# A change to a kernel

A Trainium2 kernel in Tile for eight cores. Each change is traced through the code before it is run; then its result is given, and at the end why.

## The reference

~~~python
import jax, jax.numpy as jnp
from jax import lax
import numpy as np
D_MODEL = 1024
BATCH = 1
SEQ = 512
DEPTH = 1
CHUNK = 64
ROPE_THETA = 10000.0
RMS_EPS = 1e-6
NEG_INF = -1e30
A_HEADS = 8
A_HEAD_DIM = 64
A_WIDTH = A_HEADS * A_HEAD_DIM
IDX_HEADS = 8
IDX_DIM = 64
IDX_ROPE_DIM = 32
TOPK_MAX = 256
SPARSE_Q_BLOCK = 32
B_HEADS = 8
B_NOPE_DIM = 64
B_ROPE_DIM = 32
B_QK_DIM = B_NOPE_DIM + B_ROPE_DIM
B_V_DIM = 64
B_WIDTH = B_HEADS * B_V_DIM
Q_LORA = 384
KV_LORA = 256
DENSE_Q_BLOCK = 128
D_MIX = A_WIDTH + B_WIDTH
IN_SPLITS = (A_WIDTH, A_WIDTH, A_WIDTH, A_WIDTH, IDX_HEADS * IDX_DIM, IDX_DIM, IDX_HEADS,
             Q_LORA, KV_LORA, B_ROPE_DIM, B_WIDTH)
D_IN = 4 * A_WIDTH + IDX_HEADS * IDX_DIM + IDX_DIM + IDX_HEADS + Q_LORA + KV_LORA + B_ROPE_DIM + B_WIDTH
kernel_name = "hybrid_dsa_mla_parallel_heads"
def rms_norm(x, g):
    xf = x.astype(jnp.float32)
    y = xf * lax.rsqrt(jnp.mean(xf * xf, axis=-1, keepdims=True) + RMS_EPS)
    return (y * g.astype(jnp.float32)).astype(x.dtype)
def rope(x, pos):
    d = x.shape[-1]
    half = d // 2
    freqs = jnp.power(ROPE_THETA, -jnp.arange(half, dtype=jnp.float32) * 2.0 / d)
    ang = pos.astype(jnp.float32)[:, None] * freqs[None, :]
    cos = jnp.cos(ang)[None, :, None, :]
    sin = jnp.sin(ang)[None, :, None, :]
    xf = x.astype(jnp.float32)
    x1, x2 = xf[..., :half], xf[..., half:]
    return jnp.concatenate([x1 * cos - x2 * sin, x2 * cos + x1 * sin], axis=-1).astype(x.dtype)
def chunk_limit(pos):
    return (pos // CHUNK + 1) * CHUNK
def indexer_sparse_attention(q, k, v, q_idx, k_idx, w_idx, pos):
    B, S, H, dh = q.shape
    topk = min(TOPK_MAX, S // 4)
    nblk = S // SPARSE_Q_BLOCK
    key_pos = jnp.arange(S, dtype=jnp.int32)
    idx_scale = (IDX_DIM * IDX_HEADS) ** -0.5
    att_scale = dh ** -0.5
    def to_blocks(a):
        return jnp.moveaxis(a.reshape(B, nblk, SPARSE_Q_BLOCK, *a.shape[2:]), 1, 0)
    def block(args):
        qb, qib, wb, pb = args
        limit = chunk_limit(pb)
        rel = jax.nn.relu(jnp.einsum('bqhd,bsd->bqhs', qib, k_idx).astype(jnp.float32))
        score = jnp.einsum('bqhs,bqh->bqs', rel, wb.astype(jnp.float32)) * idx_scale
        admissible = key_pos[None, :] < limit[:, None]
        score = jnp.where(admissible[None], score, NEG_INF)
        _, sel = lax.top_k(score, topk)
        valid = sel < limit[None, :, None]
        k_sel = jax.vmap(lambda kb, ib: kb[ib])(k, sel)
        v_sel = jax.vmap(lambda vb, ib: vb[ib])(v, sel)
        logits = jnp.einsum('bqhd,bqkhd->bhqk', qb, k_sel).astype(jnp.float32) * att_scale
        logits = jnp.where(valid[:, None], logits, NEG_INF)
        p = jax.nn.softmax(logits, axis=-1).astype(v.dtype)
        return jnp.einsum('bhqk,bqkhd->bqhd', p, v_sel)
    out = lax.map(block, (to_blocks(q), to_blocks(q_idx), to_blocks(w_idx),
                          pos.reshape(nblk, SPARSE_Q_BLOCK)))
    return jnp.moveaxis(out, 0, 1).reshape(B, S, H, dh)
def chunk_causal_attention(q, k, v, pos):
    B, S, H, dq = q.shape
    dv = v.shape[-1]
    nblk = S // DENSE_Q_BLOCK
    scale = dq ** -0.5
    def block(args):
        qb, pb = args
        logits = jnp.einsum('bqhd,bshd->bhqs', qb, k).astype(jnp.float32) * scale
        mask = pos[None, :] < chunk_limit(pb)[:, None]
        logits = jnp.where(mask[None, None], logits, NEG_INF)
        p = jax.nn.softmax(logits, axis=-1).astype(v.dtype)
        return jnp.einsum('bhqs,bshd->bqhd', p, v)
    qbl = jnp.moveaxis(q.reshape(B, nblk, DENSE_Q_BLOCK, H, dq), 1, 0)
    out = lax.map(block, (qbl, pos.reshape(nblk, DENSE_Q_BLOCK)))
    return jnp.moveaxis(out, 0, 1).reshape(B, S, H, dv)
def setup_float32(seed: int = 0) -> dict:
    key = jax.random.key(0)
    ks = jax.random.split(key, 12)
    f32 = jnp.float32
    def gain(k, n):
        return 1.0 + 0.02 * jax.random.normal(k, (DEPTH, n), f32)
    x = jax.random.normal(ks[0], (BATCH, SEQ, D_MODEL), f32)
    norm_gain = gain(ks[1], D_MODEL)
    w_in = jax.random.normal(ks[2], (DEPTH, D_MODEL, D_IN), f32) * D_MODEL ** -0.5
    a_q_norm = gain(ks[3], A_HEAD_DIM)
    a_k_norm = gain(ks[4], A_HEAD_DIM)
    b_q_latent_norm = gain(ks[5], Q_LORA)
    b_kv_latent_norm = gain(ks[6], KV_LORA)
    w_uq = jax.random.normal(ks[7], (DEPTH, Q_LORA, B_HEADS * B_QK_DIM), f32) * Q_LORA ** -0.5
    w_ukv = jax.random.normal(ks[8], (DEPTH, KV_LORA, B_HEADS * (B_NOPE_DIM + B_V_DIM)), f32) * KV_LORA ** -0.5
    b_q_norm = gain(ks[9], B_QK_DIM)
    b_k_norm = gain(ks[10], B_QK_DIM)
    w_out = jax.random.normal(ks[11], (DEPTH, D_MIX, D_MODEL), f32) * D_MIX ** -0.5
    return {"x": x, "norm_gain": norm_gain, "w_in": w_in, "a_q_norm": a_q_norm,
            "a_k_norm": a_k_norm, "b_q_latent_norm": b_q_latent_norm,
            "b_kv_latent_norm": b_kv_latent_norm, "w_uq": w_uq, "w_ukv": w_ukv,
            "b_q_norm": b_q_norm, "b_k_norm": b_k_norm, "w_out": w_out}
def reference_float32(x, norm_gain, w_in, a_q_norm, a_k_norm, b_q_latent_norm, b_kv_latent_norm,
              w_uq, w_ukv, b_q_norm, b_k_norm, w_out):
    B, S, _ = x.shape
    pos = jnp.arange(S, dtype=jnp.int32)
    offsets = [int(o) for o in np.cumsum(IN_SPLITS)[:-1]]
    h = x
    for l in range(DEPTH):
        xn = rms_norm(h, norm_gain[l])
        proj = xn @ w_in[l]
        (q_a, k_a, v_a, g_a, q_i, k_i, w_i,
         c_q, c_kv, k_rope, g_b) = jnp.split(proj, offsets, axis=-1)
        q_a = rope(rms_norm(q_a.reshape(B, S, A_HEADS, A_HEAD_DIM), a_q_norm[l]), pos)
        k_a = rope(rms_norm(k_a.reshape(B, S, A_HEADS, A_HEAD_DIM), a_k_norm[l]), pos)
        v_a = v_a.reshape(B, S, A_HEADS, A_HEAD_DIM)
        q_i = q_i.reshape(B, S, IDX_HEADS, IDX_DIM)
        q_i = jnp.concatenate([rope(q_i[..., :IDX_ROPE_DIM], pos), q_i[..., IDX_ROPE_DIM:]], axis=-1)
        k_i = k_i[:, :, None, :]
        k_i = jnp.concatenate([rope(k_i[..., :IDX_ROPE_DIM], pos), k_i[..., IDX_ROPE_DIM:]], axis=-1)[:, :, 0, :]
        o_a = indexer_sparse_attention(q_a, k_a, v_a, q_i, k_i, w_i, pos)
        q_b = (rms_norm(c_q, b_q_latent_norm[l]) @ w_uq[l]).reshape(B, S, B_HEADS, B_QK_DIM)
        kv = (rms_norm(c_kv, b_kv_latent_norm[l]) @ w_ukv[l]).reshape(B, S, B_HEADS, B_NOPE_DIM + B_V_DIM)
        k_nope, v_b = kv[..., :B_NOPE_DIM], kv[..., B_NOPE_DIM:]
        k_rope_h = jnp.broadcast_to(k_rope[:, :, None, :], (B, S, B_HEADS, B_ROPE_DIM))
        k_b = jnp.concatenate([k_nope, k_rope_h], axis=-1)
        q_b = rms_norm(q_b, b_q_norm[l])
        k_b = rms_norm(k_b, b_k_norm[l])
        q_b = jnp.concatenate([q_b[..., :B_NOPE_DIM], rope(q_b[..., B_NOPE_DIM:], pos)], axis=-1)
        k_b = jnp.concatenate([k_b[..., :B_NOPE_DIM], rope(k_b[..., B_NOPE_DIM:], pos)], axis=-1)
        o_b = chunk_causal_attention(q_b, k_b, v_b, pos)
        mixed = jnp.concatenate([o_a.reshape(B, S, A_WIDTH) * jax.nn.silu(g_a),
                                 o_b.reshape(B, S, B_WIDTH) * jax.nn.silu(g_b)], axis=-1)
        h = h + mixed @ w_out[l]
    return h
_drawn_inputs = setup_float32
def setup_float32(seed=0):
    import zlib
    import numpy as np
    out = dict(_drawn_inputs(seed))
    spreads = {}
    factors = {'norm_gain': 6.317,
     'a_q_norm': 8.0,
     'a_k_norm': 8.0,
     'b_q_latent_norm': 8.0,
     'b_kv_latent_norm': 8.0,
     'b_q_norm': 8.0,
     'b_k_norm': 8.0}
    for name, (base, spread) in spreads.items():
        noise = np.random.default_rng([zlib.crc32(name.encode()), seed]).standard_normal(out[name].shape)
        drawn = base * np.exp(spread * noise) if base else spread * noise
        out[name] = __import__('jax').numpy.asarray(drawn.astype(out[name].dtype))
    for name, factor in factors.items():
        out[name] = (out[name] * factor).astype(out[name].dtype)
    return out
def setup_inputs():
    return {k: jnp.asarray(v).astype(jnp.bfloat16) for k, v in setup_float32(0).items()}
def reference(**inputs):
    out = reference_float32(**{k: v.astype(jnp.float32) for k, v in inputs.items()})
    return jax.tree.map(lambda v: v.astype(jnp.bfloat16), out)
~~~

## The kernel

This version passes the check below. Parts that the changes do not touch are left out, as marked.

~~~python
import numpy as np
from concourse import mybir
import concourse.bass as bass
BF = mybir.dt.bfloat16
F16 = mybir.dt.float16
F32 = mybir.dt.float32
ACT = mybir.ActivationFunctionType
ALU = mybir.AluOpType
AX = mybir.AxisListType
NEG = -1e30
ITERS = 3
HS = (0, 0, 1, 0, 0, 0, 1, 1)
HT = {5: 1, 6: 1, 7: 1, 8: 1, 9: 0}
HE = 1
DC = (1, 5, 6, 7)
def input_shard_spec():
    a = ("core_a", "core_b", "hbm")
    return {"w_uq": (None, None, a), "w_ukv": (None, None, a),
            "b_q_latent_norm": (None, a), "b_kv_latent_norm": (None, a)}
def _rope_tables():
    pos = np.arange(512, dtype=np.float32)
    def cs(d):
        h = d // 2
        fr = np.power(np.float32(10000.0), -np.arange(h, dtype=np.float32) * 2.0 / d).astype(np.float32)
        ang = (pos[:, None] * fr[None, :]).astype(np.float32)
        return np.cos(ang), np.sin(ang)
    def lay(a):
        return a.reshape(4, 128, -1).transpose(1, 0, 2).reshape(128, -1)
    ca, sa = cs(64)
    cb, sb = cs(32)
    return lay(np.concatenate([ca, -sa, sa], 1)), lay(np.concatenate([cb, -sb, sb], 1))
def _tables():
    def rows(c, d):
        r0 = 32 * ((c - 2) // 2) + 16 * d + 8 * (c % 2)
        return slice(r0, r0 + 8)
# ... lines 36 to 49 left out
    NT = 4 + 4 * ITERS + 4 * (ITERS - 1) + 1 + 4 + 8
# ... lines 51 to 53 left out
    tk = np.zeros((96, NT))
    sg = np.array([1, 1, -1, -1.0])
    for d in range(2):
        iv = np.arange(1, 5) + 4 * d
        for c in range(2, 8):
# ... lines 59 to 61 left out
            st = [(hi - lo) / 9 ** k for k in range(1, ITERS + 1)]
            row = list(sg * (lo + iv * st[0]))
            for k in range(ITERS):
                row += list(sg * st[k])
            for k in range(ITERS - 1):
                row += list(sg * iv * (st[k + 1] - st[k]))
            row += [8.002]
            row += [128, 128, 2 * 128 - 512, 2 * 128 - 512]
# ... lines 70 to 82 left out
def kernel(tc, ins, outs):
# ... lines 84 to 89 left out
    def const(name, arr, dt=F32):
        npdt = {F32: np.float32, BF: ml_dtypes.bfloat16, F16: np.float16}[dt]
        return nc.inline_tensor(np.ascontiguousarray(arr.astype(npdt)), name=name)
# ... lines 93 to 96 left out
    d_rid = const("c_rid", rid, BF)
    sp, ac, dve, pe, pl = nc.sync, nc.scalar, nc.vector, nc.tensor, nc.gpsimd
    ac.preload_act_table_set("natural_log_exp_and_others")
    pid = sp.partition_id()
    pidp = pl.partition_id()
    wv = w_in.rearrange("(p k) c -> p k c", k=8)
    with (
        tc.sbuf_pool(name="sb", bufs=1) as sb,
        tc.tile_pool(name="pst", bufs=2, space=bass.MemoryType.PSUM) as pst,
        tc.tile_pool(name="psm", bufs=2, space=bass.MemoryType.PSUM) as psm,
        tc.tile_pool(name="psx", bufs=1, space=bass.MemoryType.PSUM) as psx,
        tc.tile_pool(name="pss", bufs=3, space=bass.MemoryType.PSUM) as pss,
# ... lines 109 to 111 left out
    ):
        T = lambda name, shape, dt=F32: sb.tile(shape, dt, name=name)
        ev_q = [T(f"ev_q{j}", [128, 8, 16], F16) for j in range(3)]
        ev_c = T("ev_c", [100, 8, 512], F16)
        ev_s = T("ev_s", [16, 512], BF)
        ev_m = [T(f"ev_m{t}", [128, 128 * (t + 1)], BF) for t in range(1, 4)]
        ev_a = T("ev_a", [128, 4, 64], F16)
        ev_b = T("ev_b", [128, 4, 64], F16)
        ev_o = [T(f"ev_o{h}", [64, 8, 256], BF) for h in range(4)]
        pkt = T("pkt", [128, 500], BF)
        g8 = T("g8", [128, 8], BF)
        wi = T("wi", [128, 8, 136], BF)
        xs = T("xs", [128, 4, 1024], BF)
        pft = T("pft", [128, pf.shape[1]])
        sp.dma_start(out=pkt[:], in_=d_pk[:, :])
        ac.dma_start(out=wi[:, :, 64:136], in_=wv[:, :, 2560:2632])
        sp.dma_start(out=wi[:, :, 0:64], in_=wv[:, :, bass.ds(pid * 64 + 2048, 64)])
        ac.dma_start(out=g8[:], in_=ins["norm_gain"][0].rearrange("(p k) -> p k", k=8))
        for t in range(4):
            (ac if t < 2 else sp).dma_start(out=xs[:, t, :], in_=x[128 * t:128 * (t + 1), :])
        sp.dma_start(out=pft[:], in_=d_pf[:, :])
        wl = T("wl", [128, 8, 100], BF)
        pl.memset(wl[:, :, 48:64], 0.0)
        sp.dma_start(out=wl[:, :, 0:48], in_=wv[:, :, bass.ds(pid * 48 + 2632, 48)])
        sp.dma_start(out=wl[:, :, 64:96], in_=wv[:, :, bass.ds(pid * 32 + 3016, 32)])
        sp.dma_start(out=wl[:, :, 96:100], in_=wv[:, :, bass.ds(pid * 4 + 3272, 4)])
        gl = T("gl", [100, 1], BF)
        pl.memset(gl[:], 1.0)
        sp.dma_start(out=gl[0:48], in_=ins["b_q_latent_norm"][0].rearrange("(p o) -> p o", o=1))
        sp.dma_start(out=gl[64:96], in_=ins["b_kv_latent_norm"][0].rearrange("(p o) -> p o", o=1))
        wa = T("wa", [128, 8, 320], BF)
        for j, o in enumerate((0, 512, 1024, 1536, 3304)):
            sp.dma_start(out=wa[:, :, 64 * j:64 * j + 64], in_=wv[:, :, bass.ds(pid * 64 + o, 64)])
        gA = T("gA", [128, 128], BF)
        sp.dma_start(out=gA[:, 0:64], in_=ins["a_q_norm"][0:1, :].to_broadcast([128, 64]))
        sp.dma_start(out=gA[:, 64:128], in_=ins["a_k_norm"][0:1, :].to_broadcast([128, 64]))
        gBT = T("gBT", [64, 2], BF)
        sp.dma_start(out=gBT[:, 0:1], in_=ins["b_q_norm"][0:1, 0:64].rearrange("o p -> p o"))
        sp.dma_start(out=gBT[:, 1:2], in_=ins["b_k_norm"][0:1, 0:64].rearrange("o p -> p o"))
        gB = T("gB", [128, 2, 32], BF)
        sp.dma_start(out=gB[:, 0], in_=ins["b_q_norm"][0:1, 64:96].to_broadcast([128, 32]))
        sp.dma_start(out=gB[:, 1], in_=ins["b_k_norm"][0:1, 64:96].to_broadcast([128, 32]))
        tA = T("tA", [128, 4, 96])
        sp.dma_start(out=tA[:], in_=d_tabA.rearrange("p (t c) -> p t c", t=4))
        wc = T("wc", [48, 8, 96], BF)
        sp.dma_start(out=wc[:], in_=ins["w_uq"][0].rearrange("(r p) c -> p r c", r=8))
        wkv = T("wkv", [100, 8, 160], BF)
        pl.memset(wkv[64:100], 0.0)
        wuv = ins["w_ukv"][0].rearrange("(r p) c -> p r c", r=8)
        sp.dma_start(out=wkv[64:96, :, 0:64], in_=wuv[:, :, 0:64])
        sp.dma_start(out=wkv[64:96, :, 96:160], in_=wuv[:, :, 64:128])
        sp.dma_start(out=wkv[96:100, :, 64:96], in_=d_rid[:, :, :])
        cnt_ = T("cnt_", [96, 2, 512], BF)
        sp.dma_start(out=cnt_[:], in_=d_cn[:, :, :])
        wo = T("wo", [128, 2, 4, 1024], BF)
        wov = ins["w_out"][0].rearrange("(b h q f) c -> b h q f c", b=2, h=8, q=4)
        xr = T("xr", [128, 512], BF)
        for hf in range(2):
            sp.dma_start(out=xr[64 * hf:64 * hf + 64, :], in_=x[bass.ds(pid * 64, 64), 512 * hf:512 * hf + 512])
        dum = T("dum", [128, 512], BF)
        dve.memset(dum[:], 0.0)
        idb = pkt[:, 0:128]
        dmk = pkt[0:1, 128:384]
        ind = pkt[0:100, 384:386]
        ind2 = pkt[0:16, 386:388]
# ... lines 177 to 187 left out
        tDf = pft[0:96, o:o + 1]
        tgt = pft[0:96, o + 1:o + 5]
        iot = pft[0:96, o + 5:o + 13]
        E = mybir.EngineType
        with tc.collective(
            replica_groups=[list(range(8))],
            shared_outs=[*[e[:] for e in ev_q], ev_c[:], ev_s[:], *[e[:] for e in ev_m], ev_a[:], ev_b[:], *[e[:] for e in ev_o]],
            sems=10,
        ) as cc, tc.manual_schedule(engines={E.PE, E.Activation, E.DVE, E.Pool}):
            idf = T("idf", [128, 128], F16)
            wih = T("wih", [128, 8, 136], F16)
            wil = T("wil", [128, 8, 136], F16)
            wif = T("wif", [128, 2, 136])
# ... lines 201 to 211 left out
            def warm(n, w=512, tile=None):
                pw = tile if tile is not None or not n else psx.tile([128, 512], F32, name="i")
                for _ in range(n):
                    pe.matmul(pw[:, 0:w], dum[:, 0:128], dum[:, 0:w], start=True, stop=True)
            def lnexp(dst, src, scale, eps=1e-6):
                shp = list(src.shape)
                v = wk.tile(shp, F32, name="rs_" + "x".join(map(str, shp)))
                dve.tensor_scalar(out=v[:], in0=src, scalar1=scale, scalar2=eps, op0=ALU.mult, op1=ALU.add)
                ac.activation(v[:], v[:], ACT.Ln)
                ac.activation(dst, v[:], ACT.Exp, scale=-0.5)
            def xtr(t):
                xk = xs[:, t, :].rearrange("p (q k) -> p k q", k=8)
                for half in range(2):
                    ps = pst.tile([128, 4, 128], BF, name="tr")
                    for k in range(4):
                        pe.transpose(ps[:, k, :], xk[:, 4 * half + k, :], idb)
                    dst = xT[:, 4 * half:4 * half + 4, 128 * t:128 * t + 128]
                    if half and t:
                        ac.copy(dst, ps[:])
                    else:
                        dve.tensor_copy(dst, ps[:])
            def sqx(t):
                junk = wk.tile([128, 1024], BF, name="junk")
                if t < 3:
                    ac.activation(junk[:], xs[:, t, :], ACT.Square, accum_out=ssx[:, t:t + 1])
                else:
                    dve.scalar_tensor_tensor(out=junk[:], in0=xs[:, t, :], scalar=1.0, in1=xs[:, t, :],
                                             op0=ALU.mult, op1=ALU.mult, accum_out=ssx[:, t:t + 1])
            psi_box = []
            def psi_mm(t):
                if not psi_box:
                    psi_box.append(psx.tile([128, 4, 128], F32, name="i"))
                psi = psi_box[0]
                for k in range(8):
                    for n, w in enumerate((wih, wil)):
                        pe.matmul(psi[:, t, :], xT[:, k, 128 * t:128 * t + 128], w[:, k, 0:128],
                                  start=(k == 0 and n == 0), stop=(k == 7 and n == 1))
            def half_r(t):
                lnexp(r[:, t - 1:t + 1], ssx[:, t - 1:t + 1], 1.0 / 1024)
            def half_rope(t, fill=(), mid=()):
                psi = psi_box[0]
                s2 = slice(t - 1, t + 1)
                for u in (t - 1, t):
                    ac.mul(qk[:, u].rearrange("p q d -> p (q d)"), psi[:, u, :], r[:, u:u + 1])
# ... lines 256 to 270 left out
            def half_tr(t):
                psq = pst.tile([128, 2, 128], F16, name="tr")
# ... lines 273 to 278 left out
                psk = pst.tile([128, 2, 2, 128], F16, name="tr")
# ... lines 280 to 302 left out
            def pa_qk(t, ks=range(8)):
                if t == 0:
                    vps["qk"] = psm.tile([128, 4, 128], F32, name="mm")
                for k in ks:
                    pe.matmul(vps["qk"][:, t, :], xT[:, k, 128 * t:128 * t + 128], wah[:, k, 0:128],
                              start=(k == 0), stop=(k == 7))
            def pa_vg(t):
                if t % 2 == 0:
                    vps["vg", t // 2] = (psm, psx)[t // 2].tile([128, 2, 192], F32, name=("mm", "i")[t // 2])
                for k in range(8):
                    pe.matmul(vps["vg", t // 2][:, t % 2, :], xT[:, k, 128 * t:128 * t + 128], wah[:, k, 128:320],
                              start=(k == 0), stop=(k == 7))
            def vg_ev(t):
                ac.mul(vg[:, t, :], vps["vg", t // 2][:, t % 2, :], r[:, t:t + 1])
            def a_gain():
                ac.copy(pa[:], vps["qk"][:])
            def tab(q, C, S, t, g, gs, w):
                pl.tensor_tensor(out=C[:, :, q], in0=t[:, :, 0:w].unsqueeze(2).to_broadcast([128, 4, 2, w]),
                                 in1=g[:, q].unsqueeze(1).to_broadcast([128, 4, 2, w]), op=ALU.mult)
                pl.tensor_tensor(out=S[:, :, q], in0=t[:, :, w:3 * w].rearrange("p t (h d) -> p t h d", h=2),
                                 in1=gs[:, q].unsqueeze(1).to_broadcast([128, 4, 2, w]), op=ALU.mult)
            def b_tab():
                gv2 = gB[:].rearrange("p q (h d) -> p q h d", h=2)
                pl.tensor_scalar_mul(gB32[:, 0], gv2[:, 0], float(96.0 ** -0.5))
                pl.tensor_copy(gB32[:, 1], gv2[:, 1])
                for h in range(2):
                    pl.tensor_copy(gBs[:, :, h], gB32[:, :, 1 - h])
                pl.memset(gBc[64:96], 1.0)
                pl.tensor_tensor(out=gBc[0:64], in0=gBT[:, 0:1], in1=gBT[:, 1:2], op=ALU.mult)
                pl.tensor_scalar_mul(gBc[0:64], gBc[0:64], float(96.0 ** -0.5))
                for q in (1, 0):
                    tab(q, bC, bS, tB, gB32, gBs, 16)
            def a_tab():
                g4 = gA32[:].rearrange("p q (h d) -> p q h d", h=2)
                for h in range(2):
                    pl.tensor_copy(gAs[:, :, h], g4[:, :, 1 - h])
                for q in range(2):
                    tab(q, tC, tS, tA, g4, gAs, 32)
            def a_sq():
                ac.activation(sqA[:], vps["qk"][:], ACT.Square)
            def a_norm():
                yield dve.tensor_reduce(out=ssA[:], in_=sqA[:].rearrange("p t (q d) -> p (t q) d", q=2), axis=AX.X, op=ALU.add)
                yield dve.tensor_tensor(out=ssA[:].rearrange("p (t q) -> p t q", q=2),
                                        in0=ssA[:].rearrange("p (t q) -> p t q", q=2),
                                        in1=r2[:].unsqueeze(2).to_broadcast([128, 4, 2]), op=ALU.mult)
                yield lnexp(rA[:], ssA[:], 1.0 / 64)
                yield dve.tensor_tensor(out=rA[:].rearrange("p (t q) -> p t q", q=2),
                                        in0=rA[:].rearrange("p (t q) -> p t q", q=2),
                                        in1=r[:].unsqueeze(2).to_broadcast([128, 4, 2]), op=ALU.mult)
# ... lines 352 to 354 left out
            def wah_k(k, e):
                def f():
                    if e is dve:
                        dve.tensor_scalar(out=wah[:, k, :], in0=wa[:, k, :], scalar1=g32[:, k:k + 1], scalar2=None,
                                          op0=ALU.mult)
                    else:
                        ac.mul(wah[:, k, :], wa[:, k, :], g32[:, k:k + 1])
                return f
# ... lines 363 to 393 left out
            psc = psm.tile([100, 512], F32, name="mm")
            def psc_mm(t):
                for k in range(8):
                    pe.matmul(psc[:, 128 * t:128 * t + 128], wlh[:, k, :], xT[:, k, 128 * t:128 * t + 128],
                              start=(k == 0), stop=(k == 7))
# ... lines 399 to 413 left out
            psw = psx.tile([8, 48], F32, name="i")
# ... lines 415 to 419 left out
            pssq = pst.tile([2, 512], F32, name="tr")
# ... lines 421 to 429 left out
            isq = cc.remote_dma_broadcast_einops(ev_s[:], sqs[:], remote_sem=cc.sems[2], repeat="R p f -> S (R p) f")
            cc.wait_inc(cc.sems[0], iq, acquire=[e[:] for e in ev_q])
            cc.wait_inc(cc.sems[1], ic, acquire=[ev_c[:]])
            cc.wait_inc(cc.sems[2], isq, acquire=[ev_s[:]])
            pl.memset(wo[0:1, :, :, 0:1], 0.0)
            for b in (0, 1):
# ... lines 436 to 441 left out
            psh = psx.tile([128, 48], F32, name="i")
# ... lines 443 to 461 left out
            def search_b(k, cv, pre, mid=()):
# ... lines 463 to 466 left out
                pn = pst.tile([96, 1], F32, name="tr")
# ... lines 468 to 485 left out
            def a_mul():
                pl.tensor_tensor(out=a1[:], in0=pav, in1=tC[:], op=ALU.mult)
            def a_mul2(h):
                pl.tensor_tensor(out=a2[:, :, :, h], in0=pav[:, :, :, 1 - h], in1=tS[:, :, :, h], op=ALU.mult)
            def a_add():
                pl.tensor_tensor(out=a1[:], in0=a1[:], in1=a2[:], op=ALU.add)
            def a_scale():
                dve.tensor_tensor(out=qkh[:], in0=a1[:].rearrange("p t q h d -> p (t q) (h d)"),
                                  in1=rA[:].unsqueeze(2).to_broadcast([128, 8, 64]), op=ALU.mult)
            tps = {}
            def a_tr(q):
                ps = tps["a", q] = psm.tile([64, 512], F16, name="mm")
                for t in range(4):
                    pe.transpose(ps[:, 128 * t:128 * t + 128], qkh[:, 2 * t + q, :], idf[:])
            def a_cp(q):
                dve.tensor_copy((qTA, kTA)[q][:], tps["a", q][:])
# ... lines 502 to 515 left out
            def b_r():
                psr = pst.tile([128, 4, 2], F32, name="tr")
                for t in range(4):
                    pe.matmul(psr[:, t, :], ev_s[:, 128 * t:128 * t + 128], ind2, start=True, stop=True)
                dve.tensor_tensor(out=r2[:], in0=r[:], in1=r[:], op=ALU.mult)
                dve.tensor_tensor(out=ml[:], in0=psr[:], in1=r2[:].unsqueeze(2).to_broadcast([128, 4, 2]), op=ALU.mult)
                lnexp(rl[:].rearrange("p a b -> p (a b)"), ml[:].rearrange("p a b -> p (a b)"), 1.0)
            def b_r2():
                dve.tensor_tensor(out=rl[:], in0=rl[:], in1=r[:].unsqueeze(2).to_broadcast([128, 4, 2]), op=ALU.mult)
                dve.tensor_tensor(out=rl2[:], in0=rl[:], in1=rl[:], op=ALU.mult)
            def b_mm():
                bps["q"] = pss.tile([128, 4, 96], F32, name="S")
                bps["k"] = pss.tile([128, 4, 96], F32, name="S")
                bps["v"] = pss.tile([128, 4, 64], F32, name="S")
                for key, lo, hi, w in (("k", 64, 100, wkv[64:100, :, 0:96]), ("q", 0, 48, wc[:]),
                                       ("v", 64, 100, wkv[64:100, :, 96:160])):
                    for t in range(4):
                        for R in range(8):
                            pe.matmul(bps[key][:, t, :], ev_c[lo:hi, R, 128 * t:128 * t + 128], w[:, R, :],
                                      start=(R == 0), stop=(R == 7))
            def b_gain(q):
                ac.copy(pb[:, :, q, :], bps["qk"[q]][:, :, 64:96])
            def b_sq(q):
                ac.activation(sqB[:, :, q, :], bps["qk"[q]][:], ACT.Square)
            def b_v():
                dve.tensor_tensor(out=vb[:], in0=bps["v"][:], in1=rl[:, :, 1:2].to_broadcast([128, 4, 64]), op=ALU.mult)
            def b_red0():
                dve.tensor_reduce(out=ssB[:, :, 0:1], in_=sqB[:, :, 0, :].unsqueeze(2), axis=AX.X, op=ALU.add)
            def b_red1():
                dve.tensor_reduce(out=ssB[:, :, 1:2], in_=sqB[:, :, 1, 0:64].unsqueeze(2), axis=AX.X, op=ALU.add)
                dve.tensor_reduce(out=ssB[:, :, 2:3], in_=sqB[:, :, 1, 64:96].unsqueeze(2), axis=AX.X, op=ALU.add)
            def b_norm():
                yield dve.tensor_tensor(out=ssB[:, :, 2], in0=ssB[:, :, 2], in1=r2[:], op=ALU.mult)
                yield dve.tensor_tensor(out=ssB[:, :, 0:2], in0=ssB[:, :, 0:2], in1=rl2[:], op=ALU.mult)
                yield dve.tensor_tensor(out=ssB[:, :, 1], in0=ssB[:, :, 1], in1=ssB[:, :, 2], op=ALU.add)
                yield lnexp(fB[:, :, 0:2], ssB[:, :, 0:2], 1.0 / 96)
                yield dve.tensor_tensor(out=fB[:, :, 2], in0=fB[:, :, 1], in1=r[:], op=ALU.mult)
                yield dve.tensor_tensor(out=fB[:, :, 0:2], in0=fB[:, :, 0:2], in1=rl[:], op=ALU.mult)
            pbr = pb[:].rearrange("p t q (h d) -> p t q h d", h=2)
            def b_mul(q):
                pl.tensor_tensor(out=b1[:, :, q], in0=pbr[:, :, q], in1=bC[:, :, q], op=ALU.mult)
                for h in range(2):
                    pl.tensor_tensor(out=b2[:, :, q, h], in0=pbr[:, :, q, 1 - h], in1=bS[:, :, q, h], op=ALU.mult)
            def b_add():
                pl.tensor_tensor(out=b1[:], in0=b1[:], in1=b2[:], op=ALU.add)
            def b_scale(q):
                dve.tensor_tensor(out=qkb[:, :, q, 0:64], in0=bps["qk"[q]][:, :, 0:64],
                                  in1=fB[:, :, q:q + 1].to_broadcast([128, 4, 64]), op=ALU.mult)
            def b_rope(q):
                pl.tensor_tensor(out=qkb[:, :, q, 64:96], in0=b1[:, :, q].rearrange("p t h d -> p t (h d)"),
                                  in1=fB[:, :, 2 * q:2 * q + 1].to_broadcast([128, 4, 32]), op=ALU.mult)
            def b_tr(q):
                ps = tps["b", q] = pst.tile([96, 512], F16, name="tr")
                for t in range(4):
                    pe.transpose(ps[:, 128 * t:128 * t + 128], qkb[:, t, q, :], idf[:])
            def b_cp(q):
                if q:
                    ac.copy(kTB[:], tps["b", q][:])
                else:
                    dve.tensor_scalar(out=qTB[:], in0=tps["b", q][:], scalar1=gBc[:], scalar2=None, op0=ALU.mult)
            class Att:
                def __init__(self, t, qT, kT, v, mask, gate, mix, pool, name):
                    self.__dict__.update(t=t, qT=qT, kT=kT, v=v, mask=mask, gate=gate, mix=mix, pool=pool, name=name)
                def scores(self, n=0):
                    t, L = self.t, 128 * (self.t + 1)
                    self.S = self.pool.tile([128, 512], F32, name=self.name)
                    warm(n, tile=self.S)
                    pe.matmul(self.S[:, 0:L], self.qT[:, 128 * t:128 * t + 128], self.kT[:, 0:L], start=True, stop=False)
                    if self.mask is None:
                        pe.matmul(self.S[:, L - 128:L], dmk[:, 0:128], dmk[:, 128:256], start=False, stop=True)
                def addmask(self):
                    pe.matmul(self.S[:, 0:128 * (self.t + 1)], idb, self.mask[:], start=False, stop=True)
                def mx(self):
                    self.L = 128 * (self.t + 1)
                    self.nm = wk8.tile([128, 1], F32, name="nm")
                    dve.tensor_reduce(out=self.nm[:], in_=self.S[:, 0:self.L], axis=AX.X, op=ALU.max, negate=True)
                def ex(self):
                    self.P = wk8.tile([128, 512], F16, name="P")
                    self.Z = wk8.tile([128, 1], F32, name="Z")
                    ac.activation(self.P[:, 0:self.L], self.S[:, 0:self.L], ACT.Exp, bias=self.nm[:], accum_out=self.Z[:])
                def tr(self):
                    self.pt = pst.tile([128, 4, 128], F16, name="tr")
                    for kb in range(self.t + 1):
                        pe.transpose(self.pt[:, kb, :], self.P[:, 128 * kb:128 * kb + 128], idf[:])
                def rc(self):
                    self.rz = wk8.tile([128, 1], F32, name="rz")
                    dve.reciprocal(self.rz[:], self.Z[:])
                def cp(self, f):
                    t = self.t
                    self.PT = wk4.tile([128, 4, 128], F16, name="PT")
                    f(self.PT[:, 0:t + 1, :], self.pt[:, 0:t + 1, :])
                def pv(self):
                    t = self.t
                    self.po = pox[:, 64 * self.slot:64 * self.slot + 64]
                    for kb in range(t + 1):
                        pe.matmul(self.po, self.PT[:, kb, :], self.v[:, kb, :], start=(kb == 0), stop=(kb == t))
                def fin(self):
                    dve.scalar_tensor_tensor(out=self.mix[:, self.t, :], in0=self.po, scalar=self.rz[:], in1=self.gate,
                                             op0=ALU.mult, op1=ALU.mult)
                def mt(self):
                    pe.transpose(self.mT[:, self.t], self.mix[:, self.t, :], idf[:])
                def mcp(self, f):
                    f(self.ms[:, 2 * self.t:2 * self.t + 2].rearrange("p r t -> p (r t)"), self.mT[:, self.t])
            def send_mix(ms, ev, sem):
                n = cc.remote_dma_broadcast_einops(ev[:], ms[:], remote_sem=sem,
                                                   rearrange="R (q f) S t -> S (R f) q t", sizes={"q": 4, "f": 16})
                cc.wait_inc(sem, n, acquire=[ev[:]])
            mixa = T("mixa", [128, 4, 64], F16)
            mixb = T("mixb", [128, 4, 64], F16)
            va = vg[:, :, 0:64]
            AB = [Att(t, qTB, kTB, vb, None, sg[:, t, 64:128], mixb, pss, "S") for t in range(4)]
            AA = [Att(t, qTA, kTA, va, None if t == 0 else ev_m[t - 1], sg[:, t, 0:64], mixa,
                      pss, "S") for t in range(4)]
            pa_qk(1, range(4))
            for j in (2, 1, 0):
                L = 128 * (j + 2)
                S = pss.tile([128, 512], F32, name="S")
                lq = ev_q[j][:].rearrange("p h q -> p (h q)")
                pe.matmul(S[:, 0:L], lq, kk[:, 0:L], start=True, stop=False)
                pe.matmul(S[:, 0:L], lq[0:64], klo[:, 0:L], start=False, stop=True)
                if j == 1:
                    dve.tensor_scalar_max(rel[j][:, 0:L], S[:, 0:L], 0.0)
                else:
                    ac.activation(rel[j][:, 0:L], S[:, 0:L], ACT.Relu)
            psc2 = psx.tile([96, 512], F32, name="i")
            for j in (2, 1, 0):
                L = 128 * (j + 2)
                pe.matmul(psc2[32 * j:32 * j + 32, :], wsel[:, j].rearrange("p d i -> p (d i)"), rel[j][:],
                          start=True, stop=True)
            junk2 = T("junk2", [96, 512], F16)
            SS = T("SS", [96, 1])
# ... lines 647 to 650 left out
            ja = T("ja", [96, 2, 512], F16)
            ac.activation(junk2[:], psc2[:], ACT.Square, accum_out=SS[:])
            b_r()
            lnexp(rs[:], SS[:], 1.0 / 512, 1e-30)
            b_r2()
            dve.scalar_tensor_tensor(out=s16[:], in0=psc2[:], scalar=rs[:], in1=cnt_[:, 0, :], op0=ALU.mult, op1=ALU.add)
            def sn_fin():
                ac.mul(sn[:], psc2[:], rs[:])
                pl.tensor_tensor(out=sn[:], in0=sn[:], in1=cnt_[:, 1, :], op=ALU.add)
            def mask_sends():
                tot = 0
                for t in range(1, 4):
                    L = 128 * (t + 1)
                    tot += cc.remote_dma_broadcast_einops(
                        ev_m[t - 1][:], mk[32 * (t - 1):32 * t - 16, 0:L], remote_sem=cc.sems[4],
                        repeat="R (a i) f -> S (a R i) f", sizes={"a": 2, "i": 8})
                cc.wait_inc(cc.sems[4], tot, acquire=[e[:] for e in ev_m])
            b_mm()
            b_gain(1)
# ... lines 670 to 692 left out
            a_mul()
            na, nb = a_norm(), b_norm()
            search_b(2, cv, pre, [nb, nb])
            wt = pst.tile([128, 512], F32, name="tr")
            warm(6, tile=wt)
            next(nb)
            hi = tt_box[0][:, 0:1]
            Sf = T("Sf", [96, 1])
            z = T("z", [96, 512])
            m8 = T("m8", [96, 8])
            j8 = T("j8", [96, 8])
            thr = T("thr", [96, 1])
            mk = T("mk", [96, 512], BF)
            next(nb)
            ac.activation(ja[:, 0], sn[:], ACT.Sign, scale=-1.0, bias=hi, accum_out=Sf[:])
            dve.scalar_tensor_tensor(out=z[:], in0=sn[:], scalar=hi, in1=sn[:], op0=ALU.is_lt, op1=ALU.mult)
            a_sq()
            next(nb)
            next(nb)
            b_rope(1)
            b_rope(0)
            a_mul2(0)
            b_scale(1)
            b_tr(1)
            b_scale(0)
            b_tr(0)
            b_cp(1)
            dve.max(out=m8[:], in_=z[:])
            dve.tensor_scalar(out=Sf[:], in0=Sf[:], scalar1=258.0, scalar2=272.0, op0=ALU.max, op1=ALU.min)
            b_cp(0)
            dve.scalar_tensor_tensor(out=j8[:], in0=iot, scalar=Sf[:], in1=m8[:], op0=ALU.is_equal, op1=ALU.mult,
                                     accum_out=thr[:])
            for t in range(4):
                vg_ev(t)
            B, A = AB, AA
            B[3].scores(2)
            B[2].scores()
            dve.tensor_scalar(out=mk[:], in0=sn[:], scalar1=thr[:], scalar2=NEG, op0=ALU.is_lt, op1=ALU.mult)
            mask_sends()
            a_mul2(1)
            a_add()
            next(na)
            dve.tensor_scalar_max(gc[:], gv, -40.0)
            ac.activation(ge[:], gc[:], ACT.Exp, scale=-1.0)
            next(na)
            next(na)
            B[3].mx()
            next(na)
            B[3].ex()
            B[1].scores(6)
            a_scale()
            ac.activation(ge[:], ge[:], ACT.Ln, bias=1.0)
            B[2].mx()
            a_tr(1)
            a_tr(0)
            B[2].ex()
            a_cp(1)
            a_cp(0)
            ac.activation(ge[:], ge[:], ACT.Exp, scale=-1.0)
            for h in (1, 0):
                hs = slice(64 * h, 64 * h + 64)
                pl.tensor_tensor(out=sg[:, :, hs], in0=gv[:, :, hs], in1=ge[:, :, hs], op=ALU.mult)
            pox = psx.tile([128, 512], F32, name="i")
            order = [B[3], B[2], B[1], A[3], B[0], A[2], A[1], A[0]]
            msT = {}
            for nm_, g in (("b", B), ("a", A)):
                mT = psm.tile([64, 4, 128], F16, name="mm")
                msT[nm_] = T("ms" + nm_, [64, 8, 64], F16)
                for o_ in g:
                    o_.mT, o_.ms = mT, msT[nm_]
            for i, o_ in enumerate(order):
                o_.slot = i % 3
            def S(i):
                if i < 8:
                    order[i].scores(HS[i])
                    if order[i].mask is not None:
                        order[i].addmask()
            po = None
            for i in range(10):
                if i < 8:
                    order[i].tr()
                S(i + 3)
                if i == 5:
                    po = [pss.tile([128, 512], F32, name="S") for _ in range(2)]
                if i + 2 < 8:
                    order[i + 2].mx()
                    order[i + 2].ex()
                if i < 8:
                    order[i].rc()
                    order[i].cp(dve.tensor_copy if i in DC else ac.copy)
                if 1 <= i < 9:
                    order[i - 1].pv()
                    order[i - 1].fin()
                if 2 <= i < 10:
                    order[i - 2].mt()
                    order[i - 2].mcp(ac.copy if i < 8 else dve.tensor_copy)
                    if i - 2 == 4:
                        send_mix(msT["b"], ev_b, cc.sems[3])
                if i >= 5:
                    warm(HT[i], tile=po[0])
            send_mix(msT["a"], ev_a, cc.sems[5])
            def proj(b, ev, n, first, last):
                for q in range(4):
                    for hf in range(2):
                        c0 = 512 * hf + 256 * n
                        pe.matmul(po[n][64 * hf:64 * hf + 64, 0:256], ev[:, q, :], wo[:, b, q, c0:c0 + 256],
                                  start=first and q == 0, stop=last and q == 3)
            for n in range(2):
                proj(1, ev_b, n, True, False)
            warm(HE, tile=pox)
            oo = T("oo", [128, 512], BF)
            for n in range(2):
                proj(0, ev_a, n, False, True)
                c = slice(256 * n, 256 * n + 256)
                dve.tensor_tensor(out=oo[:, c], in0=po[n][:, 0:256], in1=xr[:, c], op=ALU.add)
                for hf in range(2):
                    g = 2 * n + hf
                    inc = cc.remote_dma_broadcast_einops(ev_o[g][:], oo[64 * hf:64 * hf + 64, c], remote_sem=cc.sems[6 + g],
                                                         repeat="R p f -> S p R f")
                    cc.wait_inc(cc.sems[6 + g], inc, acquire=[ev_o[g][:]])
        ov = out.rearrange("(r p) (h n d) -> h n p r d", r=8, h=2, n=2)
        for n in range(2):
            for hf in range(2):
                [sp, ac][hf].dma_start(out=ov[hf, n], in_=ev_o[2 * n + hf][:])
~~~

## The check

Each version is built for the chip and then run in the instruction-level simulator with its race detector on. The run must end, and the outputs must be finite and agree with the reference within bounds. A version can fail by a data race, a semaphore race, a deadlock, NaN or inf, wrong values, a read of memory that it has not written, or a refusal by the build. The simulator fills memory that was never written with NaN and refuses most reads of bytes that still belong to an earlier tile. Tile gives a tile its slot at its first write; tiles of one tag take their slots in the order in which the code first writes them, while other ready work may be reordered; a deadlock over slots is found when the kernel is built. The race detector takes semaphore waits and drains, with what follows from them, as order. Queue order serves between TensorE's matmuls and transposes, except in the row-tile case below; on another engine it does not order a compute instruction's write after an earlier compute instruction's read, whatever the distance. It also counts as data races, when nothing orders them, two engines on one PSUM bank and 32-partition quadrant, reads included; two matmuls from different row tiles of one tiling mode into one bank and quadrant; and two Pool instructions in which different Q7 cores both read or both write the same 16 partitions, the cores being counted from each operand's start partition. A wait on an engine's compute instruction covers its earlier compute instructions. Most reads of SBUF or PSUM bytes last written under another tensor's name are refused, padding included.

## Change 1, to the kernel above

~~~diff
--- before.py
+++ after.py
@@ -115,9 +115,10 @@
         ev_c = T("ev_c", [100, 8, 512], F16)
         ev_s = T("ev_s", [16, 512], BF)
         ev_m = [T(f"ev_m{t}", [128, 128 * (t + 1)], BF) for t in range(1, 4)]
-        ev_a = T("ev_a", [128, 4, 64], F16)
-        ev_b = T("ev_b", [128, 4, 64], F16)
-        ev_o = [T(f"ev_o{h}", [64, 8, 256], BF) for h in range(4)]
+        ev_h = T("ev_h", [128, 8, 32], F16)
+        ev_a = T("ev_a", [128, 4, 32], F16)
+        ev_b = T("ev_b", [128, 4, 32], F16)
+        ev_o = [T("ev_oh", [128, 8, 256], BF)] + [T(f"ev_o{h}", [64, 8, 256], BF) for h in range(2)]
         pkt = T("pkt", [128, 500], BF)
         g8 = T("g8", [128, 8], BF)
         wi = T("wi", [128, 8, 136], BF)
@@ -165,9 +166,10 @@
         sp.dma_start(out=cnt_[:], in_=d_cn[:, :, :])
         wo = T("wo", [128, 2, 4, 1024], BF)
         wov = ins["w_out"][0].rearrange("(b h q f) c -> b h q f c", b=2, h=8, q=4)
-        xr = T("xr", [128, 512], BF)
-        for hf in range(2):
-            sp.dma_start(out=xr[64 * hf:64 * hf + 64, :], in_=x[bass.ds(pid * 64, 64), 512 * hf:512 * hf + 512])
+        xr = T("xr", [128, 2, 256], BF)
+        for b in range(2):
+            for c in range(4):
+                sp.dma_start(out=xr[32 * c:32 * c + 32, b, :], in_=x[bass.ds(pid * 32 + 256 * b, 32), 256 * c:256 * c + 256])
         dum = T("dum", [128, 512], BF)
         dve.memset(dum[:], 0.0)
         idb = pkt[:, 0:128]
@@ -191,7 +193,7 @@
         E = mybir.EngineType
         with tc.collective(
             replica_groups=[list(range(8))],
-            shared_outs=[*[e[:] for e in ev_q], ev_c[:], ev_s[:], *[e[:] for e in ev_m], ev_a[:], ev_b[:], *[e[:] for e in ev_o]],
+            shared_outs=[*[e[:] for e in ev_q], ev_c[:], ev_s[:], *[e[:] for e in ev_m], ev_h[:], ev_a[:], ev_b[:], *[e[:] for e in ev_o]],
             sems=10,
         ) as cc, tc.manual_schedule(engines={E.PE, E.Activation, E.DVE, E.Pool}):
             idf = T("idf", [128, 128], F16)
@@ -610,21 +612,16 @@
                     for kb in range(t + 1):
                         pe.matmul(self.po, self.PT[:, kb, :], self.v[:, kb, :], start=(kb == 0), stop=(kb == t))
                 def fin(self):
-                    dve.scalar_tensor_tensor(out=self.mix[:, self.t, :], in0=self.po, scalar=self.rz[:], in1=self.gate,
+                    dve.scalar_tensor_tensor(out=self.mix[:, self.t], in0=self.po, scalar=self.rz[:], in1=self.gate,
                                              op0=ALU.mult, op1=ALU.mult)
-                def mt(self):
-                    pe.transpose(self.mT[:, self.t], self.mix[:, self.t, :], idf[:])
-                def mcp(self, f):
-                    f(self.ms[:, 2 * self.t:2 * self.t + 2].rearrange("p r t -> p (r t)"), self.mT[:, self.t])
-            def send_mix(ms, ev, sem):
+            def send_mix(ms, ev, sem, q):
                 n = cc.remote_dma_broadcast_einops(ev[:], ms[:], remote_sem=sem,
-                                                   rearrange="R (q f) S t -> S (R f) q t", sizes={"q": 4, "f": 16})
+                                                   rearrange="R (q f) S t -> S (R f) q t", sizes={"q": q, "f": 16})
                 cc.wait_inc(sem, n, acquire=[ev[:]])
-            mixa = T("mixa", [128, 4, 64], F16)
-            mixb = T("mixb", [128, 4, 64], F16)
+            mix = T("mix", [128, 4, 128], F16)
             va = vg[:, :, 0:64]
-            AB = [Att(t, qTB, kTB, vb, None, sg[:, t, 64:128], mixb, pss, "S") for t in range(4)]
-            AA = [Att(t, qTA, kTA, va, None if t == 0 else ev_m[t - 1], sg[:, t, 0:64], mixa,
+            AB = [Att(t, qTB, kTB, vb, None, sg[:, t, 64:128], mix[:, :, 64:128], pss, "S") for t in range(4)]
+            AA = [Att(t, qTA, kTA, va, None if t == 0 else ev_m[t - 1], sg[:, t, 0:64], mix[:, :, 0:64],
                       pss, "S") for t in range(4)]
             pa_qk(1, range(4))
             for j in (2, 1, 0):
@@ -753,21 +750,36 @@
                 hs = slice(64 * h, 64 * h + 64)
                 pl.tensor_tensor(out=sg[:, :, hs], in0=gv[:, :, hs], in1=ge[:, :, hs], op=ALU.mult)
             pox = psx.tile([128, 512], F32, name="i")
-            order = [B[3], B[2], B[1], A[3], B[0], A[2], A[1], A[0]]
-            msT = {}
-            for nm_, g in (("b", B), ("a", A)):
-                mT = psm.tile([64, 4, 128], F16, name="mm")
-                msT[nm_] = T("ms" + nm_, [64, 8, 64], F16)
-                for o_ in g:
-                    o_.mT, o_.ms = mT, msT[nm_]
+            order = [B[3], B[2], B[1], A[3], A[2], B[0], A[1], A[0]]
             for i, o_ in enumerate(order):
                 o_.slot = i % 3
+            mT = psm.tile([128, 2, 128], F16, name="mm")
+            mT0 = psm.tile([64, 2, 2, 128], F16, name="mm")
+            ms = T("ms", [128, 8, 32], F16)
+            msa = T("msa", [64, 8, 32], F16)
+            msb = T("msb", [64, 8, 32], F16)
+            def move(t, dst, b, f):
+                src, ps = (mix[:, t], mT[:, t % 2]) if b is None else (mix[:, t, 64 * b:64 * b + 64], mT0[:, b, t])
+                pe.transpose(ps, src, idf[:])
+                f(dst[:, 4 * (t % 2):4 * (t % 2) + 4].rearrange("p r t -> p (r t)"), ps)
             def S(i):
                 if i < 8:
                     order[i].scores(HS[i])
                     if order[i].mask is not None:
                         order[i].addmask()
             po = None
+            oo = T("oo", [128, 2, 256], BF)
+            def proj(h, ev, q0, q1, first, last):
+                for q in range(q0, q1):
+                    for c in range(4):
+                        pe.matmul(po[h][32 * c:32 * c + 32, 0:256], ev[:, q - q0, :], wo[:, q // 4, q % 4, 256 * c:256 * c + 256],
+                                  start=first and q == q0, stop=last and q == q1 - 1)
+            def residual(h):
+                dve.tensor_tensor(out=oo[:, h], in0=po[h][:, 0:256], in1=xr[:, h], op=ALU.add)
+                for g, ps_ in ((0, slice(0, 128)),) if h == 0 else ((1, slice(0, 64)), (2, slice(64, 128))):
+                    inc = cc.remote_dma_broadcast_einops(ev_o[g][:], oo[ps_, h], remote_sem=cc.sems[7 + g],
+                                                         repeat="R p f -> S p R f")
+                    cc.wait_inc(cc.sems[7 + g], inc, acquire=[ev_o[g][:]])
             for i in range(10):
                 if i < 8:
                     order[i].tr()
@@ -783,34 +795,30 @@
                 if 1 <= i < 9:
                     order[i - 1].pv()
                     order[i - 1].fin()
-                if 2 <= i < 10:
-                    order[i - 2].mt()
-                    order[i - 2].mcp(ac.copy if i < 8 else dve.tensor_copy)
-                    if i - 2 == 4:
-                        send_mix(msT["b"], ev_b, cc.sems[3])
+                if i == 5:
+                    move(3, ms, None, ac.copy)
+                if i == 6:
+                    move(2, ms, None, ac.copy)
+                    send_mix(ms, ev_h, cc.sems[3], 8)
+                if i == 7:
+                    move(1, msb, 1, ac.copy)
+                    move(0, msb, 1, ac.copy)
+                    send_mix(msb, ev_b, cc.sems[5], 4)
+                if i == 8:
+                    move(1, msa, 0, ac.copy)
+                    proj(0, ev_h, 0, 8, True, True)
+                if i == 9:
+                    move(0, msa, 0, dve.tensor_copy)
+                    send_mix(msa, ev_a, cc.sems[6], 4)
+                    residual(0)
                 if i >= 5:
-                    warm(HT[i], tile=po[0])
-            send_mix(msT["a"], ev_a, cc.sems[5])
-            def proj(b, ev, n, first, last):
-                for q in range(4):
-                    for hf in range(2):
-                        c0 = 512 * hf + 256 * n
-                        pe.matmul(po[n][64 * hf:64 * hf + 64, 0:256], ev[:, q, :], wo[:, b, q, c0:c0 + 256],
-                                  start=first and q == 0, stop=last and q == 3)
-            for n in range(2):
-                proj(1, ev_b, n, True, False)
+                    warm(HT[i], tile=po[1])
+            proj(1, ev_b, 4, 8, True, False)
             warm(HE, tile=pox)
-            oo = T("oo", [128, 512], BF)
-            for n in range(2):
-                proj(0, ev_a, n, False, True)
-                c = slice(256 * n, 256 * n + 256)
-                dve.tensor_tensor(out=oo[:, c], in0=po[n][:, 0:256], in1=xr[:, c], op=ALU.add)
-                for hf in range(2):
-                    g = 2 * n + hf
-                    inc = cc.remote_dma_broadcast_einops(ev_o[g][:], oo[64 * hf:64 * hf + 64, c], remote_sem=cc.sems[6 + g],
-                                                         repeat="R p f -> S p R f")
-                    cc.wait_inc(cc.sems[6 + g], inc, acquire=[ev_o[g][:]])
-        ov = out.rearrange("(r p) (h n d) -> h n p r d", r=8, h=2, n=2)
-        for n in range(2):
-            for hf in range(2):
-                [sp, ac][hf].dma_start(out=ov[hf, n], in_=ev_o[2 * n + hf][:])
+            proj(1, ev_a, 0, 4, False, True)
+            residual(1)
+        ov = out.rearrange("(h r p) (c d) -> h c p r d", h=2, r=8, c=4)
+        for c in range(4):
+            sp.dma_start(out=ov[1, c], in_=ev_o[0][32 * c:32 * c + 32])
+        for c in range(4):
+            [sp, ac][c // 2].dma_start(out=ov[0, c], in_=ev_o[1 + c // 2][32 * (c % 2):32 * (c % 2) + 32])
~~~

### Trace

**Step 1. The hunks, in order.**
- Landing buffers: `ev_h` [128,8,32] is new. `ev_a` and `ev_b` become [128,4,32]. `ev_o` becomes one [128,8,256] and two [64,8,256].
- `xr` becomes [128,2,256], filled by eight DMAs over `b` and `c`.
- `shared_outs` gains `ev_h`; `sems=10` stays.
- `Att` loses `mt` and `mcp`. `send_mix` takes `q`. One `mix` [128,4,128] replaces `mixa` and `mixb`.
- `order` swaps entries 4 and 5. `mT` and `mT0` take tag "mm". `ms`, `msa`, `msb`, `move`, `proj` and `residual` are new or rewritten.
- The loop tail has moves, three sends, an early `proj(0, ...)` and `residual(0)`. Warm-ups go to `po[1]`.
- `ov` is split by half, core, row and four column blocks, with eight output DMAs.

The wo load loop, `_tables` and the search bodies are left out or partly left out; nothing below guesses at them.

**Step 2. Space and semaphores.** Per partition, `ev_h` adds 512 bytes, and `ev_a` and `ev_b` lose 512 together. `ev_o` falls from 16 KiB to 12 KiB. Semaphores in use are 0, 1, 2 and 4 earlier, then 3 (`ev_h`), 5 (`ev_b`), 6 (`ev_a`) and 7, 8, 9 (`cc.sems[7 + g]`, g = 0..2). All ten are distinct, each with one wait target, so no wait can be met by another stream's increments.

**Step 3. Is each `mix` tile complete before `move` reads it?** `fin` of entry i-1 runs in trip i. The order is B3, B2, B1, A3, A2, B0, A1, A0.
- Trip 5, `move(3)`: B3 finished in trip 1 and A3 in trip 4.
- Trip 6, `move(2)`: B2 in trip 2; A2 is entry 4, trip 5.
- Trip 7, `move(1)` and `move(0)` with b=1: B1 in trip 3; B0 is entry 5, trip 6.
- Trip 8: A1 is entry 6, trip 7. Trip 9: A0 is entry 7, trip 8.

Every source slice has been written by `out=self.mix[:, self.t]` under the name `mix`.

**Step 4. Shapes and banks of `move`.** For t=3, `mix[:, 3]` is 128 by 128 and lands in `mT[:, 1]`; `dst[:, 4:8]` flattens to 128 columns. For b=1, t=0, a [128,64] source lands in `mT0[:, 1, 0]`, 64 by 128. The outputs are F16 like the inputs, which the Trainium skill's PSUM page allows for transposes, and the runs are even and aligned. Could PE writing `mT[:, 0]` collide with ACT reading `mT[:, 1]` in the same bank? Both are accesses of one tile, and Tile serializes a same-bank pair of two engines within a tensor.

**Step 5. Slots.** Tag "mm" has two buffers. The two `a_tr` tiles are last read by `a_cp`, before the loop. `mT` is first written in trip 5 and `mT0` in trip 7, so each finds a freed slot. Tag "S" has three: entries 5, 6 and 7 hold them at trip 5. `po[1]` is first written by `warm(HT[5], tile=po[1])` and follows entry 5, whose `ex` was in trip 3. `po[0]` is first written in trip 8 and follows entry 6, whose `ex` was in trip 4. No cycle arises.

**Step 6. Can the early `proj(0, ev_h, ...)` stall all cores?** PE needs `ev_h` in trip 8. Each core's send in trip 6 depends on transposes ahead of that on PE and on ACT copies. No core's send depends on its own later projection, so the data arrives.

**Step 7. Projection matmuls.** `ev[:, q - q0, :]` is K=128, M=32; the output starts at partition 32c, c = 0..3, a legal column-tile start. Each first matmul clears only its own bank and quadrant, as the skill's PSUM page describes, so the four groups do not clear each other. All use the full row range, so row tiles do not meet. The warm-ups into `po[1]` end with trip 8 (`HT[9]` is 0), ahead of `proj(1, ...)`, whose q=4 trip starts fresh; `ev_a` continues with `first` False.

**Step 8. Which positions does each half carry?** `ms` takes t=2 into destinations 0..3 and t=3 into 4..7, 32 positions each. Destination core S therefore receives positions 256+32S onward in `ev_h`. With `q` 0..3 holding A dimensions and 4..7 B dimensions, `wo[:, q // 4, q % 4, ...]` pairs correctly. `po[0]` is thus the projection of the upper half of the sequence. `msa` and `msb` take t=0 and t=1, so `po[1]` is the lower half, rows 32S onward.

**Step 9. Does the output agree?** `ov[1, c]` is rows 256+32r+p, read from `ev_o[0]`, which `residual(0)` sends. `ov[0, c]` is read from `ev_o[1]` and `ev_o[2]`, 64 partitions each, sent by `residual(1)`. Column block c sits at partitions 32c in both. Index 0 means the upper half here too, consistent with step 8.

**Step 10. Does the residual agree?** `residual(h)` computes `in0=po[h][:, 0:256], in1=xr[:, h]`. The load is `xr[32 * c:32 * c + 32, b, :]` from `x[bass.ds(pid * 32 + 256 * b, 32), ...]`. For b=0 on core 3 this is rows 96..127; for b=1, rows 352..383. Yet `po[0]` on core 3 belongs to rows 352..383. So `oo[:, 0]` is the projection of rows 352..383 plus x of rows 96..127, and it is stored to output rows 352..383. `oo[:, 1]` has the opposite mistake. No printed line swaps the index: the load uses `b` straight, `residual` uses `h` straight, and the store alone reverses it.

**Step 11. Is the error large enough?** x is unit normal, so each output element is off by the difference of two independent draws, about 1.4 rms, on all 512 rows. Values carry gains of 6.3 or 8 and gates of several units, so the output is perhaps 30 rms; the relative error is several percent. That is far above bf16 rounding, though the exact bound is not printed.

**Step 12. Remaining accesses.** `oo[:, 1]` is written while `oo[:, 0]` may still be sending, but the columns are disjoint. `pox` keeps its slots i % 3 with Tile's ordering.

**Step 13. Forecast.** The build and the run are expected to end without race or hang. The swapped residual halves are certain on every schedule and produce finite, wrong outputs. The only doubt is the looseness of the bound against large outputs.

Verdict before the run: it gives wrong values (chance of passing: 10 in 100).

### Result

The version gave wrong values.

~~~text
AssertionError: relative error 4.655863e-02 > 2e-2
assert 0.04655863273060675 < 0.02
~~~

## Trying a fix

Step 10 of the trace found this fault: `po[0]` and `ov[1, c]` hold the upper half of the sequence, while `xr[:, 0]` loads rows from `pid * 32 + 256 * b` with b=0. The message's 0.04655863 against 0.02 is the several percent that step 11 expected. The load has to fill index 0 with the upper rows.

~~~diff
--- before.py
+++ after.py
@@ -170,5 +170,5 @@
         for b in range(2):
             for c in range(4):
-                sp.dma_start(out=xr[32 * c:32 * c + 32, b, :], in_=x[bass.ds(pid * 32 + 256 * b, 32), 256 * c:256 * c + 256])
+                sp.dma_start(out=xr[32 * c:32 * c + 32, 1 - b, :], in_=x[bass.ds(pid * 32 + 256 * b, 32), 256 * c:256 * c + 256])
         dum = T("dum", [128, 512], BF)
         dve.memset(dum[:], 0.0)
~~~

With `1 - b` as the destination index, `xr[:, 0]` holds x rows 256 + 32 * pid onward and `xr[:, 1]` rows 32 * pid onward, which match `po[0]`, `po[1]` and both stores. The eight loads keep their sizes and source addresses and still cover every byte of `xr` once, so no space, count or ordering changes. The run already reached the comparison without a race. What remains is a smaller value error that the swapped halves could have hidden. Chance of passing: 94 in 100.

The patched version passed the check.

The run confirms the pairing: the same check now passes with `1 - b` as the destination index; the patched version was not run on a chip. The patch cures the fault and adds no order. It gives up nothing of the change, since the eight loads, the early `proj(0, ev_h, 0, 8, True, True)` and the split sends stay. Reading `xr[:, 1 - h]` in `residual` would mend it equally well.

## Why change 1 failed

Operands that are added element by element must stand for the same rows, and an index over halves means only what the code that fills it makes it mean. The rule comes from the code. Before the change, `xr` held one block of 64 rows per core, with `hf` choosing only columns, so no index over halves of the sequence could disagree. A chip would compute the same wrong sum on every schedule (not run).

The trace in hindsight. Step 10 decided it, resting on the half found in step 8 and the store traced in step 9. Two wordings are loose. Step 10's "the store alone reverses it" leaves out the moves and `proj(0, ev_h, ...)`, which also put the upper half at index 0, as step 8 found. Step 9's "partitions 32c in both" holds in `oo`, while in the landing buffers of the lower half block c sits at `32 * (c % 2)` of `ev_o[1 + c // 2]`. The output size of 30 rms in step 11 was a guess, though the error fits it if the measure is a ratio of norms, which is not printed. The result settles the one open doubt, the bound: the error is about 2.3 times what is allowed. The verdict rested on no left-out lines: step 8's pairing with `wo`, whose load is left out, follows from its printed shape and the earlier `proj`. The patched version passed with only the destination index of the load changed, so no second fault was hidden from this check.

To carry over. When a change regroups rows, into halves or otherwise, follow one core's actual row numbers through every operand indexed by group, the residual load included, and compare them with the store's rows.
